# Placement of deferred PSUM joins and taps relative to the interleaved attention work in the per-chunk schedule builder

A Trainium2 kernel in raw Bass, reviewed for correctness before it was run.

## The reference

~~~python
import math
import jax, jax.numpy as jnp
from jax import lax
import numpy as np
D_MODEL = 1024
BATCH = 1
SEQ = 256
DEPTH = 4
MEM_LEN = 256
N_MIXERS = 3
MIX_W = 3 * D_MODEL // 4
XATTN_HEADS = 4
XATTN_W = D_MODEL - MIX_W
XATTN_HD = XATTN_W // XATTN_HEADS
DA_HD = 64
DA_HEADS = MIX_W // (2 * DA_HD)
Q_BLOCK = 128
N_BUCKETS = 32
MAX_DISTANCE = 128
HG_DK = 128
HG_HEADS = MIX_W // HG_DK
HG_DV = MIX_W // HG_HEADS
HG_CHUNK = 64
CONV_W = 3
D_FF = ((8 * D_MODEL // 3 + 255) // 256) * 256
LN_EPS = 1e-5
ALPHA = (2 * DEPTH) ** 0.25
BETA = (8 * DEPTH) ** -0.25
N_ATTN = (DEPTH + 2) // 3
N_HGRN = (DEPTH + 1) // 3
N_CONV = DEPTH // 3
ATTN_IN = 3 * MIX_W + XATTN_W
HGRN_IN = 5 * MIX_W + XATTN_W
CONV_IN = 3 * MIX_W + XATTN_W
kernel_name = 'hybrid_diffattn_hgrn2_shortconv_encoder'
def _layer_norm(x, g, b):
    xf = x.astype(jnp.float32)
    xc = xf - jnp.mean(xf, -1, keepdims=True)
    var = jnp.mean(xc * xc, -1, keepdims=True)
    y = xc * lax.rsqrt(var + LN_EPS) * g.astype(jnp.float32) + b.astype(jnp.float32)
    return y.astype(x.dtype)
def _rms_norm(x, g):
    xf = x.astype(jnp.float32)
    y = xf * lax.rsqrt(jnp.mean(xf * xf, -1, keepdims=True) + LN_EPS)
    return (y * g.astype(jnp.float32)).astype(x.dtype)
def _dwconv3(x, w):
    xp = jnp.pad(x, ((0, 0), (1, 1), (0, 0)))
    return xp[:, :-2] * w[0] + xp[:, 1:-1] * w[1] + xp[:, 2:] * w[2]
def _t5_bucket(rel):
    half = N_BUCKETS // 2
    max_exact = half // 2
    ret = jnp.where(rel > 0, half, 0)
    n = jnp.abs(rel)
    nf = jnp.maximum(n, 1).astype(jnp.float32)
    large = max_exact + (jnp.log(nf / max_exact) / math.log(MAX_DISTANCE / max_exact)
                         * (half - max_exact)).astype(jnp.int32)
    large = jnp.minimum(large, half - 1)
    return ret + jnp.where(n < max_exact, n, large)
def _diff_attention(p, lam_params, subln, rel_bias, layer):
    b, s, _ = p.shape
    q, k, v = jnp.split(p, 3, axis=-1)
    q = q.reshape(b, s, DA_HEADS, 2, DA_HD) * (DA_HD ** -0.5)
    k = k.reshape(b, s, DA_HEADS, 2, DA_HD)
    v = v.reshape(b, s, DA_HEADS, 2 * DA_HD)
    lam_init = 0.8 - 0.6 * math.exp(-0.3 * layer)
    lp = lam_params.astype(jnp.float32)
    lam = jnp.exp(jnp.sum(lp[0] * lp[1])) - jnp.exp(jnp.sum(lp[2] * lp[3])) + lam_init
    n_blk = s // Q_BLOCK
    q_blocks = q.reshape(b, n_blk, Q_BLOCK, DA_HEADS, 2, DA_HD).transpose(1, 0, 2, 3, 4, 5)
    k_pos = jnp.arange(s, dtype=jnp.int32)
    table = rel_bias.astype(jnp.float32)
    def block(args):
        qb, blk = args
        q_pos = blk * Q_BLOCK + jnp.arange(Q_BLOCK, dtype=jnp.int32)
        bias = table[_t5_bucket(k_pos[None, :] - q_pos[:, None])].transpose(2, 0, 1)
        logits = jnp.einsum('bqhmd,bkhmd->bmhqk', qb, k).astype(jnp.float32) + bias
        probs = jax.nn.softmax(logits, axis=-1)
        w = (probs[:, 0] - lam * probs[:, 1]).astype(v.dtype)
        return jnp.einsum('bhqk,bkhe->bqhe', w, v)
    o = lax.map(block, (q_blocks, jnp.arange(n_blk, dtype=jnp.int32)))
    o = o.transpose(1, 0, 2, 3, 4).reshape(b, s, DA_HEADS, 2 * DA_HD)
    o = _rms_norm(o, subln) * (1.0 - lam_init)
    return o.reshape(b, s, MIX_W)
def _hgrn2(p, lower_bounds, norm_w, layer):
    b, s, _ = p.shape
    f32 = jnp.float32
    q, i, g, f_fw, f_bw = jnp.split(p, 5, axis=-1)
    lbw = jax.nn.softmax(lower_bounds.astype(f32), axis=0)
    lb = (jnp.cumsum(lbw, axis=0) - lbw[0])[layer][:, None, None, :]
    z = jnp.stack([f_fw, jnp.flip(f_bw, 1)]).astype(f32)
    log_f = jnp.logaddexp(jnp.log(lb), jnp.log1p(-lb) + jax.nn.log_sigmoid(z))
    k = -jnp.expm1(log_f)
    qd = jax.nn.silu(jnp.stack([q, jnp.flip(q, 1)]).astype(f32)) * (HG_DK ** -0.5)
    vd = jnp.stack([i, jnp.flip(i, 1)]).astype(f32)
    def to_chunks(t, d):
        return t.reshape(2 * b, s // HG_CHUNK, HG_CHUNK, HG_HEADS, d).transpose(1, 0, 3, 2, 4)
    mask = jnp.tril(jnp.ones((HG_CHUNK, HG_CHUNK), dtype=bool))
    def step(state, xs):
        qc, kc, vc, gc = xs
        cum = jnp.cumsum(gc, axis=2)
        rel = jnp.where(mask[:, :, None], cum[:, :, :, None, :] - cum[:, :, None, :, :], -jnp.inf)
        attn = jnp.einsum('nhtk,nhtsk,nhsk->nhts', qc, jnp.exp(rel), kc)
        o = attn @ vc + jnp.einsum('nhtk,nhkv->nhtv', qc * jnp.exp(cum), state)
        last = cum[:, :, -1:, :]
        state = (jnp.exp(last[:, :, 0, :])[..., None] * state
                 + jnp.einsum('nhsk,nhsv->nhkv', kc * jnp.exp(last - cum), vc))
        return state, o
    state0 = jnp.zeros((2 * b, HG_HEADS, HG_DK, HG_DV), f32)
    _, o = lax.scan(step, state0, (to_chunks(qd, HG_DK), to_chunks(k, HG_DK),
                                   to_chunks(vd, HG_DV), to_chunks(log_f, HG_DK)))
    o = o.transpose(1, 0, 3, 2, 4).reshape(2, b, s, HG_HEADS, HG_DV)
    o = o[0] + jnp.flip(o[1], 1)
    o = _rms_norm(o, norm_w.reshape(HG_HEADS, HG_DV)).reshape(b, s, MIX_W)
    return (o * jax.nn.silu(g.astype(f32))).astype(p.dtype)
def _short_conv(p, conv_w):
    gb, gc, h = jnp.split(p, 3, axis=-1)
    return gb * _dwconv3(gc * h, conv_w)
def _memory_attention(q, mem, w_kv):
    b, s, _ = q.shape
    m = mem.shape[1]
    km, vm = jnp.split(mem @ w_kv, 2, axis=-1)
    q = q.reshape(b, s, XATTN_HEADS, XATTN_HD) * (XATTN_HD ** -0.5)
    km = km.reshape(b, m, XATTN_HEADS, XATTN_HD)
    vm = vm.reshape(b, m, XATTN_HEADS, XATTN_HD)
    logits = jnp.einsum('bshd,bmhd->bhsm', q, km).astype(jnp.float32)
    probs = jax.nn.softmax(logits, axis=-1).astype(vm.dtype)
    return jnp.einsum('bhsm,bmhd->bshd', probs, vm).reshape(b, s, XATTN_W)
def _conv_ffn(x, w_up, w_conv, w_down):
    h = _dwconv3(x @ w_up, w_conv)
    a, v = jnp.split(h, 2, axis=-1)
    return (jax.nn.silu(a) * v) @ w_down
def setup_inputs(seed: int = 0) -> dict:
    key = jax.random.key(seed)
    ks = jax.random.split(key, 18)
    def nrm(k, shape, scale):
        return jax.random.normal(k, shape, jnp.float32) * scale
    return {
        'x': nrm(ks[0], (BATCH, SEQ, D_MODEL), 1.0),
        'mem': nrm(ks[1], (BATCH, MEM_LEN, D_MODEL), 1.0),
        'rel_bias': nrm(ks[2], (N_BUCKETS, DA_HEADS), 0.5),
        'attn_w_in': nrm(ks[3], (N_ATTN, D_MODEL, ATTN_IN), D_MODEL ** -0.5),
        'attn_lambda': nrm(ks[4], (N_ATTN, 4, DA_HD), 0.1),
        'attn_subln': 1.0 + nrm(ks[5], (N_ATTN, 2 * DA_HD), 0.02),
        'hgrn_w_in': nrm(ks[6], (N_HGRN, D_MODEL, HGRN_IN), D_MODEL ** -0.5),
        'hgrn_lower_bound': 1.0 + nrm(ks[7], (DEPTH, 2, MIX_W), 0.1),
        'hgrn_norm': 1.0 + nrm(ks[8], (N_HGRN, MIX_W), 0.02),
        'conv_w_in': nrm(ks[9], (N_CONV, D_MODEL, CONV_IN), D_MODEL ** -0.5),
        'conv_w': nrm(ks[10], (N_CONV, CONV_W, MIX_W), CONV_W ** -0.5),
        'mem_w_kv': nrm(ks[11], (DEPTH, D_MODEL, 2 * XATTN_W), D_MODEL ** -0.5),
        'w_o': nrm(ks[12], (DEPTH, D_MODEL, D_MODEL), BETA * D_MODEL ** -0.5),
        'ln_gain': 1.0 + nrm(ks[13], (DEPTH, 2, D_MODEL), 0.02),
        'ln_bias': nrm(ks[14], (DEPTH, 2, D_MODEL), 0.02),
        'ffn_w_up': nrm(ks[15], (DEPTH, D_MODEL, 2 * D_FF), D_MODEL ** -0.5),
        'ffn_conv': nrm(ks[16], (DEPTH, CONV_W, 2 * D_FF), CONV_W ** -0.5),
        'ffn_w_down': nrm(ks[17], (DEPTH, D_FF, D_MODEL), BETA * D_FF ** -0.5),
    }
def reference(x, mem, rel_bias, attn_w_in, attn_lambda, attn_subln, hgrn_w_in,
              hgrn_lower_bound, hgrn_norm, conv_w_in, conv_w, mem_w_kv, w_o,
              ln_gain, ln_bias, ffn_w_up, ffn_conv, ffn_w_down):
    for layer in range(DEPTH):
        kind, j = layer % N_MIXERS, layer // N_MIXERS
        if kind == 0:
            p = x @ attn_w_in[j]
            mixed = _diff_attention(p[..., :3 * MIX_W], attn_lambda[j], attn_subln[j], rel_bias, layer)
        elif kind == 1:
            p = x @ hgrn_w_in[j]
            mixed = _hgrn2(p[..., :5 * MIX_W], hgrn_lower_bound, hgrn_norm[j], layer)
        else:
            p = x @ conv_w_in[j]
            mixed = _short_conv(p[..., :3 * MIX_W], conv_w[j])
        recalled = _memory_attention(p[..., 3 * MIX_W if kind != 1 else 5 * MIX_W:], mem, mem_w_kv[layer])
        y = jnp.concatenate([mixed, recalled], axis=-1) @ w_o[layer]
        x = _layer_norm(ALPHA * x + y, ln_gain[layer, 0], ln_bias[layer, 0])
        f = _conv_ffn(x, ffn_w_up[layer], ffn_conv[layer], ffn_w_down[layer])
        x = _layer_norm(ALPHA * x + f, ln_gain[layer, 1], ln_bias[layer, 1])
    return x
_drawn_inputs = setup_inputs
def setup_inputs(seed=0):
    import zlib
    import numpy as np
    out = dict(_drawn_inputs(seed))
    spreads = {}
    factors = {'attn_subln': 8.0, 'hgrn_lower_bound': 8.0, 'hgrn_norm': 25.421}
    for name, (base, spread) in spreads.items():
        noise = np.random.default_rng([zlib.crc32(name.encode()), seed]).standard_normal(out[name].shape)
        drawn = base * np.exp(spread * noise) if base else spread * noise
        out[name] = __import__('jax').numpy.asarray(drawn.astype(out[name].dtype))
    for name, factor in factors.items():
        out[name] = (out[name] * factor).astype(out[name].dtype)
    return out
~~~

## The kernel before

This version deadlocked:

~~~text
DeadlockException: Deadlock detected!
simulate(): machine quiescent with 42 timeline(s) still parked — deadlock:
  core 0 I-1125: parked on DeviceAcquire { device: Engine { engine: PE, component: WAIT_STAGE }, role: OTHER, parts: DeviceParts { mask: 65535, mode: 0 } }
  core 0 I-1125: parked on SemWait { wait: SyncWait { sync_type: semaphore, id: 133, ant_name: Some("km_ready"), wait_mode: sem_ge_imm, wait_value: Some(1), wait_reg: None }, receive_overhead_ns: 29 }
  core 0 I-1126: parked on DeviceAcquire { device: Engine { engine: PE, component: WAIT_STAGE }, role: OTHER, parts: DeviceParts { mask: 65535, mode: 0 } }
  core 0 I-1127: parked on DeviceAcquire { device: Engine { engine: PE, component: WAIT_STAGE }, role: OTHER, parts: DeviceParts { mask: 65535, mode: 0 } }
  core 0 I-1128: parked on DeviceAcquire { device: Engine { engine: PE, component: WAIT_STAGE }, role: OTHER, parts: DeviceParts { mask: 65535, mode: 0 } }
  core 0 I-1130: parked on DeviceAcquire { device: Engine { engine: PE, component: WAIT_STAGE }, role: OTHER, parts: DeviceParts { mask: 65535, mode: 0 } }
  core 0 I-11824: parked on SemWait { wait: SyncWait { sync_type: semaphore, id: 138, ant_name: Some("logits_done"), wait_mode: sem_ge_imm, wait_value: Some(1), wait_reg: None }, receive_overhead_ns: 7 }
  core 0 I-11825: parked on DeviceAcquire { device: Engine { engine: DVE, component: WAIT_STAGE }, role: OTHER, parts: DeviceParts { mask: 65535, mode: 0 } }
[cut]
~~~

Parts that the change does not touch are left out, as marked.

~~~python
import math
from contextlib import ExitStack
import numpy as np
import concourse.bass as bass
from concourse import mybir
P = 128
SEQ = 256
D = 1024
KT = D // P
TT = SEQ // P
DEPTH = 4
MIX = 768
HEADS = MIX // P
PAIRS = HEADS // 2
XH = 4
XHD = 64
XW = XH * XHD
HD = 64
NB = 32
MAXD = 128
DFF = 2816
GROUPS = DFF // (2 * P)
UPT = 2 * DFF // P
EPS = 1e-5
ALPHA = (2 * DEPTH) ** 0.25
UNIT = 8 * P
WARM_UP = 2
WARM_X = (2, 2)
WARM_NORM = 6
RAW, SPLIT, AHEAD = 5, 5, 4
LEVELS = 8
ALU = mybir.AluOpType
ACT = mybir.ActivationFunctionType
F32 = mybir.dt.float32
F32R = mybir.dt.float32r
U8 = mybir.dt.uint8
AX = mybir.AxisListType.X
def layer_kind(layer):
    return ("attn", "hgrn", "conv")[layer % 3]
def make_schedule():
    chunks, items = [], []
    rounded = set()
    def round_early(u):
        rounded.add(u)
        items.append(("hi", u))
    def split_units(u):
        items.extend([("lo", u)] if u in rounded else [("hi", u), ("lo", u)])
    late = []
    LATER = {"UA": "taps", "UB": "taps", "KM": "join", "VM": "join"}
    def chunk(form, role, layer, index, between=(), after=(), held=False):
        c = len(chunks)
        chunks.append((form, role, layer, index))
        levels = role in ("FF", "FB", "HQ", "HV", "HG")
        split_units(2 * c + AHEAD)
        items.append(("half", c, 0))
        if levels:
            round_early(2 * c + 1 + AHEAD)
        items.extend(between)
        items.extend(late)
        late.clear()
        if role in LATER:
            late.append((LATER[role], c))
        if not held and c:
            split_units(2 * c + 1 + AHEAD)
        items.append(("half", c, 1))
        if levels:
            round_early(2 * c + 2 + AHEAD)
        items.extend(after)
    items.append(("turn", "x", 0))
    items.append(("turn", "x", 1))
    for u in range(AHEAD):
        split_units(u)
    norms = 0
    for layer in range(DEPTH):
        kind = layer_kind(layer)
        it = lambda name, *a: (name, layer, *a)
        chunk("F", "XQ", layer, 0)
        if layer == 0:
            items.append(("turn", "mem", 0))
            split_units(1 + AHEAD)
        if kind == "attn":
            order = [("F", "QK", h) for h in range(HEADS)] + [("T", "V", 0), ("T2", "V", 1), ("T2", "V", 2)]
            at = {0: [it("xlog", 0), it("xlog", 1)], 1: [it("xexp", 0)], 2: [it("xexp", 1), it("xprob", 0)],
                  3: [it("xprob", 1)], 5: [it("log", 0), it("log", 1)],
                  6: [it("exp", 0), it("xturn", 0)], 7: [it("exp", 1), it("xpv", 0)],
                  8: [it("prob", 0), it("xturn", 1)], 9: [it("prob", 1), it("xpv", 1), it("log", 2), it("log", 3), it("turnw", 0)],
                  10: [it("exp", 2)], 11: [it("turnw", 1), it("exp", 3), it("prob", 2)],
                  12: [it("prob", 3)], 13: [it("turnw", 2), it("log", 4), it("log", 5), it("pv", 0), it("pv", 1)],
                  14: [it("ms", 0), it("exp", 4)], 15: [it("turnw", 3), it("tok", 0), it("exp", 5), it("prob", 4)],
                  16: [it("scale", 0), it("prob", 5)], 18: [it("turnw", 4), it("pv", 2), it("pv", 3), it("turnw", 5)],
                  19: [it("pv", 4), it("pv", 5), it("ms", 1), it("tok", 1), it("ms", 2)], 20: [it("scale", 1), it("tok", 2)],
                  21: [it("scale", 2)]}
            at[14].append(("seed", 2 * layer, 0))
            at[16].append(("seed", 2 * layer, 1))
            if layer == 0:
                order[1:1] = [("F", "KM", 0), ("T", "VM", 0)]
                at = {h + 4: row for h, row in at.items()}
                at[0], at[1] = [("turn", "mem", 1)], [("bias_rows",)]
                at[5].append(("prepare",))
        elif kind == "conv":
            order = [("F", "CG", 0), ("F", "CG", 1), ("F", "CB", 0), ("F", "CG", 2), ("F", "CG", 3), ("F", "CB", 1),
                     ("F", "CG", 4), ("F", "CG", 5), ("F", "CB", 2)]
            at = {0: [it("xlog", 0), it("xexp", 0), it("xlog", 1), it("xexp", 1)], 1: [it("xprob", 0), it("xprob", 1)],
                  4: [it("xturn", 0)], 5: [it("xpv", 0)], 8: [it("xturn", 1)], 9: [it("xpv", 1)]}
            at.update({15: [("seed", 2 * layer, 1)], 16: [("seed", 2 * layer, 0)]})
        else:
            order = []
            for p in range(PAIRS):
                order += [("F", "FF", p), ("F", "FB", p), ("F", "HQ", p)]
            order += [("T", "HV", 0), ("T2", "HV", 1), ("T2", "HV", 2)]
            order += [("F", "HG", p) for p in range(PAIRS)]
            at = {0: [it("xlog", 0), it("xexp", 0), it("xlog", 1), it("xexp", 1)], 1: [it("xprob", 0), it("xprob", 1)],
                  4: [it("xturn", 0)], 5: [it("xpv", 0)], 6: [it("xturn", 1)], 7: [it("xpv", 1)]}
            at[26], at[28] = [("seed", 2 * layer, 0)], [("seed", 2 * layer, 1)]
            for p, first in enumerate((7, 14, 21)):
                for n in range(LEVELS + 1):
                    at.setdefault(first + n, []).append(it("level", p, n))
                    if n + 1 < LEVELS:
                        at[first + n].append(it("keys", p, n + 1))
            for p in range(PAIRS):
                c = len(chunks) + 3 * p
                at.setdefault(6 * p + 2, []).append(("gates", c))
                at.setdefault(6 * p + 4, []).append(("gates", c + 1))
                at.setdefault(6 * p + 5, []).append(it("sums", p))
                at.setdefault(6 * p + 6, []).extend([("q0", c + 2), it("queries", p, 0)])
                at.setdefault(6 * p + 7, []).insert(len(at[6 * p + 7]) if p else 0, it("queries", p, 1))
                at.setdefault(2 * (4 * PAIRS + p) + 2, []).append(("outgate", len(chunks) + 4 * PAIRS + p))
            for h, more in {20: [it("hpv", 0)], 22: [it("ms", 0)], 23: [it("tok", 0)], 24: [it("hpv", 1)],
                            25: [it("ms", 1)], 27: [it("tok", 1)], 29: [it("scale", 0)], 30: [it("hpv", 2)],
                            31: [it("ms", 2), it("scale", 1)], 32: [it("tok", 2)], 33: [it("scale", 2)]}.items():
                at.setdefault(h, []).extend(more)
        order += [("O", "WO", (n, pair)) for n, pair in enumerate((3, 0, 1))]
        for n, (form, role, index) in enumerate(order):
            chunk(form, role, layer, index, between=at.get(2 * n, []), after=at.get(2 * n + 1, []),
                  held=role == "WO" and index[0] == 2)
        def close(form, role, index, following):
            nonlocal norms
            c, m = len(chunks), norms
            chunks.append((form, role, layer, index))
            last = m == 2 * DEPTH - 1
            items.extend([("half", c, 0), ("stats", m, 0), ("hi", 2 * c - 1 + AHEAD), ("half", c, 1)])
            items.extend([("norm", m, 0), ("lo", 2 * c - 1 + AHEAD), ("hi", 2 * c + AHEAD)])
            items.append(("stats", m, 1))
            items.extend([("norm", m, 1), ("turn", m, 0)] if following else [("norm", m, 1)] if last else
                         [("turn", m, 0), ("norm", m, 1)])
            if following:
                late.append(("join", c + 1))
                chunks.append(following)
                items.extend([("half", c + 1, 0), ("hi", 2 * c + 1 + AHEAD), ("turn", m, 1, 0), ("lo", 2 * c + AHEAD),
                              ("part", c + 1)])
            elif not last:
                items.extend([("warm",), ("early", c + 1, 0), ("turn", m, 1, 0), ("early", c + 1, 1)])
            if not following:
                items.append(("hi", 2 * c + 1 + AHEAD))
            if not last:
                items.append(("turn", m, 1, 1))
            if following:
                items.append(("half", c + 1, 1))
            else:
                items.append(("lo", 2 * c + AHEAD))
            items.append(("lo", 2 * c + 1 + AHEAD))
            if following:
                split_units(2 * c + 2 + AHEAD)
                split_units(2 * c + 3 + AHEAD)
            norms += 1
        more = layer + 1 < DEPTH
        close("O", "WO", (3, 2), ("F", "KM", layer + 1, 0) if more else None)
        for g in range(GROUPS):
            chunk("F", "UA", layer, g)
            chunk("F", "UB", layer, g, after=[("seed", 2 * layer + 1, t) for t in range(TT)] if g == 0 else ())
            if 1 <= g <= GROUPS - 3:
                chunk("O", "DN", layer, (g - 1, g - 1))
        for g in (GROUPS - 3, GROUPS - 2):
            chunk("O", "DN", layer, (g, g), held=g == GROUPS - 2)
        close("O", "DN", (GROUPS - 1, GROUPS - 1), ("T", "VM", layer + 1, 0) if more else None)
    units = 2 * len(chunks)
    return chunks, [i for i in items if i[0] not in ("hi", "lo") or i[1] < units]
def trunk_kernel(nc, stream, x, mem, rel_bias, ln, lam, subln, lower, hnorm, cconv, fconv,
                 ident_c, onehot_c, masks_c, out):
    chunks, items = make_schedule()
    nchunks = len(chunks)
    n_last_o = {layer: None for layer in range(DEPTH)}
    proj_ord = {}
    for c, (form, *_rest) in enumerate(chunks):
        if form != "O":
            proj_ord[c] = len(proj_ord)
    proj_chunk = {n: c for c, n in proj_ord.items()}
    role_ord, seen = {}, {}
    for c, (form, role, layer, index) in enumerate(chunks):
        role_ord[c] = seen.get(role, 0)
        seen[role] = role_ord[c] + 1
    sig_ord = {c: n for n, c in enumerate(c for c, ch in enumerate(chunks) if ch[1] in ("FF", "FB", "HQ", "HG"))}
    value_ord = {}
    for c, (form, role, layer, index) in enumerate(chunks):
        if role in ("V", "HV"):
            value_ord[layer, index] = len(value_ord)
    down_chunk = {(layer, index[1]): c for c, (form, role, layer, index) in enumerate(chunks) if role == "DN"}
    ordinal, seen = {}, {}
    for pos, item in enumerate(items):
        ordinal[pos] = seen.get(item[0], 0)
        seen[item[0]] = ordinal[pos] + 1
    conv_chunks = [c for c, ch in enumerate(chunks) if ch[1] in ("CG", "CB")]
    conv_wide = set(conv_chunks[2:8])
    qk_wide = {c for c, ch in enumerate(chunks) if ch[1] == "QK" and ch[3] < 3 and (ch[2] or ch[3])}
    qk_low = {c: n + 1 for n, c in enumerate(sorted(qk_wide))}
    mem_wide = {c for c, ch in enumerate(chunks) if ch[1] in ("KM", "VM")}
    xq_wide = {c for c, ch in enumerate(chunks) if ch[1] == "XQ" and ch[2]}
    conv_low = {c: n for n, c in enumerate(c for c in conv_chunks if chunks[c][1] == "CG" or c in conv_wide)}
    logit_ord = {pos: n for n, pos in enumerate(p for p, i in enumerate(items) if i[0] in ("xlog", "log"))}
    logit_name = [i[0] for i in items if i[0] in ("xlog", "log")]
    head_logit = [n for n, name in enumerate(logit_name) if name == "log"]
    exp_ord = {pos: n for n, pos in enumerate(p for p, i in enumerate(items) if i[0] in ("xexp", "exp"))}
    logits_of = {item[1]: logit_ord[pos] + 1 for pos, item in enumerate(items) if pos in logit_ord}
    prob_ord = {pos: n for n, pos in enumerate(p for p, i in enumerate(items) if i[0] in ("xturn", "turnw"))}
    prob_pos = {n: pos for pos, n in prob_ord.items()}
    prob_ord.update({pos: n for n, pos in enumerate(p for p, i in enumerate(items) if i[0] in ("xprob", "prob"))})
    xprob_ord = [prob_ord[p] for p, i in enumerate(items) if i[0] == "xprob"]
    EARLY_TURNS = {(m, t) for m in range(2 * DEPTH - 1) for t in range(TT)}
    turn_ord = {}
    for item in items:
        if item[0] == "turn":
            turn_ord.setdefault(item[1:3], len(turn_ord))
    early = {item[1] for item in items if item[0] == "early"}
    pair_ord, pv_pos = {}, {}
    side_ord, side_users = {}, ([], [])
    norm_chunk = {}
    last_chunk = None
    for pos, item in enumerate(items):
        name, banks = item[0], ()
        if name == "half":
            last_chunk = item[1]
        elif name == "stats" and item[2] == 0:
            norm_chunk[item[1]] = last_chunk
        if name == "turn" and item[1:3] in EARLY_TURNS:
            banks = ()
        elif name in ("turn", "xturn"):
            banks = (0, 1)
        elif (name == "early" and item[2] == 0 or name == "half" and item[2] == 0 and item[1] not in early) and (
                chunks[item[1]][1] in ("UA", "UB") or item[1] in xq_wide | qk_wide | mem_wide):
            banks = (proj_ord[item[1]] % 2,)
        elif name in ("turnw", "bias_rows"):
            banks = (0,)
        elif name == "scale" and layer_kind(item[1]) == "attn":
            banks = (item[2] % 2,)
        elif name == "pv" and item[2] == 4:
            banks = (0,)
        elif name == "hpv" and item[2] + 1 < PAIRS:
            banks = (1 - level_bank,)
        elif name == "hpv" or name == "scale" and layer_kind(item[1]) == "hgrn":
            banks = (0 if item[2] + 1 == PAIRS else 1,)
        elif name in ("xpv", "scale", "hpv") or (name == "pv" and item[2] % 2 == 0):
            banks = (1,)
        elif name == "level":
            banks = (item[3] % 2,)
            level_bank = item[3] % 2
        if name == "hpv" or (name == "pv" and item[2] % 2 == 0):
            p = item[2] if name == "hpv" else item[2] // 2
            pair_ord[item[1], p] = len(pair_ord)
            pv_pos[item[1], p] = pos
        for k, b in enumerate(banks):
            side_ord[pos, k] = (b, len(side_users[b]))
            side_users[b].append((pos, k))
    parted = {item[1] for item in items if item[0] == "part"}
    with ExitStack() as ctx:
        def sb(name, shape, dt=F32):
            return ctx.enter_context(nc.sbuf_tensor(name, shape, dt))
        def sem(name):
            return ctx.enter_context(nc.semaphore(name))
        PAIR = [ctx.enter_context(nc.psum_tensor(f"pair{b}", [P, 2, 512], F32)) for b in range(2)]
        PROJ, SIDE = [t[:, 0, :] for t in PAIR], [t[:, 1, :] for t in PAIR]
        ACC_PAIR = [ctx.enter_context(nc.psum_tensor(f"acc{b}", [P, 2, 512], F32)) for b in range(2)]
        ACC = [t[:, i, :] for t in ACC_PAIR for i in range(2)]
# ... lines 273 to 289 left out
        with ExitStack() as place:
            def here(name, shape, dt=F32):
                return place.enter_context(nc.sbuf_tensor(name, shape, dt))
            prob = here("prob", [P, 2, 2, 2, SEQ])
            xprobT = here("xprobT", [P, 2, 2, SEQ])
        with ExitStack() as place:
            gate = here("gate", [P, PAIRS, 512])
            OD = here("od", [P, PAIRS, 2, 2, P])
# ... lines 298 to 324 left out
        QD, KE, TOT = [[t[:, d] for d in range(2)] for t in (qd, ke, tot)]
        q0 = sb("q0", [P, HEADS, SEQ])
        ksum = sb("ksum", [P, HEADS, SEQ])
        DG = sb("dg", [P, PAIRS, 2, 2, P])
# ... lines 329 to 404 left out
        scratch = nc.dram_tensor("bias_scratch", [HEADS, 512], F32, kind="Internal").ap()
# ... lines 406 to 410 left out
        SMALL = 16 * (len(small) - 2 + 1)
# ... lines 412 to 1444 left out
def kernel(**inputs):
# ... lines 1446 to 1463 left out
    args = {k[3:]: nc.dram_tensor(k, v.shape, mybir.dt.from_np(v.dtype), kind="ExternalInput").ap()
            for k, v in arrays.items()}
    out = nc.dram_tensor("out_0", (1, SEQ, D), F32, kind="ExternalOutput").ap()
# ... lines 1467 to 1470 left out
~~~

## The change

The schedule builder emits one list of items that the compute engines walk in order. Some projection chunks (UA, UB, KM, VM) have their results finished one chunk later, through a deferred "taps" or "join" item. This version emits the deferred item right after the first half of the next chunk and before the attention steps placed there. The memory keys are then joined before the first cross-attention logits ask for them.

~~~diff
--- before.py
+++ after.py
@@ -54,11 +54,11 @@
         split_units(2 * c + AHEAD)
         items.append(("half", c, 0))
         if levels:
             round_early(2 * c + 1 + AHEAD)
-        items.extend(between)
         items.extend(late)
         late.clear()
+        items.extend(between)
         if role in LATER:
             late.append((LATER[role], c))
         if not held and c:
             split_units(2 * c + 1 + AHEAD)
~~~

## The check

The check is the build for the chip, then a run in the instruction-level simulator with its race detector on. The run must end, and the outputs must be finite and agree with the reference within bounds. The ways it can end:

A. it passes
B. a data race: two accesses to the same memory (SBUF, PSUM or DRAM) that nothing orders, a PSUM bank conflict among them
C. a semaphore race: a wait that different increments can meet, or an increment or clear that is not ordered with a wait and can change what the wait sees
D. deadlock or hang: instructions wait on each other for ever, whether the build finds the cycle, the simulator stops, or the run times out
E. NaN or inf turns up in an output or on the way
F. wrong values: finite, but they differ from the reference by more than the check allows
G. a read of memory that was never written or still holds another tile's data, or an access out of bounds
H. the build refuses the kernel: no space, an operand or instruction that the hardware rules do not allow, or a check of the builder such as low-precision accumulation
I. the chip stops the program with an error

## The review, before the run

The bodies of `half`, `join`, `xlog` and `xexp` are not shown. What follows rests on the item order, the bank tables and the deadlock report.

**What the old order did.** In layer 0 the chunks run XQ=0, QK0=1, KM=2, VM=3, QK1=4. `at` is shifted by 4, so `at[4] = xlog 0, xlog 1` is the `between` of order entry n=2, which is VM. KM's join sits in `late` and is flushed in that same chunk. The old list was half(3,0), xlog 0, xlog 1, join(2). PE stopped at `km_ready` >= 1. DVE stopped at `logits_done` >= 1, which fits DVE doing its logits work before the join that feeds PE. This is a plain two-engine cycle.

**New order in VM's chunk.** The list is now half(3,0), join(2), xlog 0, xlog 1. The join needs only half(2,0) and half(2,1), which PE issues before any xlog. Afterwards `km_ready` can reach 1, PE can run xlog 0, and `logits_done` can reach 1. The reported cycle is gone.

**The other place that moves.** `late` and `between` must both be non-empty for the swap to matter.
- UA, UB, DN and XQ chunks have an empty `between`.
- From layer 1 on, KM is flushed in UA 0 and VM in XQ, so both are unchanged.
- The only other case is QK1 in layer 0, where xexp 1, xprob 0, join(3) becomes join(3), xexp 1, xprob 0.
- join(3) needs half(3,1). PE issues that after both xlogs and before half(4,0), so it needs nothing from xexp 1 or xprob 0, provided the two logits tiles have separate banks.
- `xlog` is absent from the SIDE table. Four blocks of 256 keys fill one [P, 2, 512] pair, so two ACC pairs would hold both tiles. This is inferred.

**Weight slots (SPLIT = 5, AHEAD = 4).**
- VM's halves use units 6 and 7, both split in chunk 1.
- Unit 10, split before half(3,0), reuses unit 5's slot and waits for half(2,1). That half precedes the xlogs.
- Unit 11 comes after the join and xlogs and reuses unit 6's slot, freed by half(3,0).
- Unit 12 in chunk 4 reuses unit 7's slot, so half(3,1) is already required before the moved join.
- No weight slot closes a new cycle.

**PROJ and SIDE banks.**
- `proj_ord` 2, 3, 4, 5 gives KM bank 0, VM bank 1, QK1 bank 0, QK2 bank 1.
- half(4,0) needs KM's join, one chunk earlier in the list. half(5,0) needs VM's join, also one chunk earlier.
- In `side_users`, `join`, `xlog`, `xexp` and `xprob` take no SIDE bank, so every `side_ord` value is unchanged.
- Bank 0 in layer 0 is used first by the turns, `bias_rows`, half KM, then half QK1, each after its predecessor's release.

**Ordinals.** `logit_ord`, `exp_ord` and `prob_ord` count only their own item kinds, and the order within each kind is unchanged. `prob_pos` and `pv_pos` store positions, but all are derived from the same final list. Waits computed from these tables stay consistent.

**Later layers.** KM's SIDE bank is next wanted by UB 0, after the join in UA 0. VM's is next wanted at the earliest by the second chunk after it, following the join in XQ. Both are in order.

**Races and numerics.** The arithmetic does not change. The `km` write comes before the PE read through `km_ready`. The Trainium skill's PSUM page says VectorE may take at most one tensor input from PSUM. The join of PROJ and SIDE must respect that, but its body is not part of this change.

**Least trust.** The join path for KM and VM deserves it. The earlier run stopped before the first memory-key consumer, so that path's values, releases and hazards in layers 1 to 3 have not been exercised. Same-engine dependencies around the moved DVE instructions come next, since the new neighbours differ.

Chances: A 62%, B 9%, C 6%, D 12%, E 1%, F 6%, G 2%, H 1%, I 1%.

Forecast: A.

## The result

The version passed the check. It also gave the right result on a Trainium2 chip.

## Why

**What the two runs decide.** The earlier version deadlocked and this one passes. The only difference is whether `items.extend(late)` stands before or after `items.extend(between)`. That swap matters only where both lists are non-empty, which happens in two layer 0 chunks. With XQ=0, QK0=1, KM=2, VM=3, QK1=4, they are chunk 3, which flushes join(2), and chunk 4, which flushes join(3). In every other call of `chunk` at least one of the two lists is empty.

**The cycle in the old order.** The shifted table puts `xlog` 0 and 1 at key 4, the `between` of VM. The old list read half(3,0), xlog 0, xlog 1, join(2).

- PE was parked at I-1125 on `km_ready` >= 1. By its name, that semaphore belongs to the finished memory keys, so the post comes with join(2), later in the list.
- I-11824 was parked on `logits_done` >= 1. By the names, that post comes from PE's logits at or behind I-1125. I-11825 was queued for the DVE wait stage, which fits I-11824 holding it.
- If VectorE performs the join and I-11824 belongs to an `xlog` item, join(2) lay behind I-11824. PE then waited for VectorE's later join, and VectorE waited for PE's later logits.

**Why the new order holds there.** The list is half(3,0), join(2), xlog 0, xlog 1. join(2) needs both halves of chunk 2, and PE issues those before any `xlog`. So `km_ready` can rise first, the logits can follow, and `logits_done` rises after them.

**The second move.** join(3) now precedes xexp 1 and xprob 0. It needs half(3,1), listed in chunk 3 after both `xlog` items. Putting the join ahead therefore adds no wait on anything listed later. The run ended, so no cycle arose.

**Bank reuse.** `banks = (proj_ord[item[1]] % 2,)` gives KM bank 0, VM bank 1, QK1 bank 0 and QK2 bank 1. half(4,0) reuses KM's bank after join(2), listed in chunk 3. half(5,0) reuses VM's bank after join(3), listed in chunk 4. The moved items hold no entry in `side_users`, so `side_ord` keeps the same values.

**Counts.** `logit_ord`, `exp_ord` and `prob_ord` number only their own kinds of item, whose order among themselves did not change. Positions such as `prob_pos` are computed from the final list.

**Slips that would break it.**
- Flushing `late` after `between` is the earlier version, and it deadlocked.
- Shifting the table by 2 instead of 4 would place `xlog` in KM's own chunk, ahead of half(2,1). PE would then wait for keys that need a half it has not yet issued (not run).
- Appending the chunk's own `LATER` entry before the flush would list its join ahead of its second half. The join would then have to wait for a later half or take an unfinished sum (not run).

**What the evidence does not settle.** The bodies of `join`, `xlog` and `half` are left out, and the deadlock report is cut. That VectorE performs the join and that I-11824 belongs to `xlog` are inferences from names and order. No run separates the two moved joins. The name `km_ready` points to the first, but whether the second was needed is open.

## On a chip

The simulator pass may leave open hazards that depend on real timing. The chip gave the right result here, but nothing shown says how many runs that covers.

## The review in hindsight

The forecast was right. The deciding step was writing out the layer 0 list before and after: "The list is now half(3,0), join(2), xlog 0, xlog 1." With the inference, made without the body of `join`, that join(2) needs only halves already issued by PE, this removed the reported cycle.

The second useful step was asking where else the swap could act ("`late` and `between` must both be non-empty for the swap to matter"). That reduced a change to a shared helper to two chunks, and both were then traced. The weight slots and PROJ and SIDE banks were checked against the same list.

Two further points rested on inference: that VectorE performs the join after its logits work, which the review worded as "fits" and then called "a plain two-engine cycle", and that the two logits tiles lie in separate banks, which it marked as inferred. The pass is consistent with both and proves neither. No real error shows in the trace. With those bodies left out, some weight on D was reasonable.

## What to carry to other kernels

When several engines walk one shared item list, place every deferred finishing step ahead of the first item whose engine waits for its result. Otherwise an engine that must do the finishing can stop first on the consumer's output. When a change reorders lists in a helper, find the calls where both lists are non-empty, write out the old and new order there, and check every moved item's producers, bank reuse and ordinals. The semaphores that a deadlock report names tell which waits to locate in that order first.
